# A change to a kernel

A Trainium2 kernel in Tile. Each change is traced through the code before it is run; then its result is given, and at the end why.

## The inputs

From the reference program:

~~~python
D_MODEL = 1024
BATCH = 1
SEQ = 512
DEPTH = 1
N_HEADS = 16
HEAD_DIM = 64
N_KV = 4
GROUP = N_HEADS // N_KV
ROPE_DIM = HEAD_DIM // 4
ROPE_THETA = 500000.0
CMP_BLOCK = 32
CMP_STRIDE = 16
CMP_HIDDEN = 4 * HEAD_DIM
SEL_BLOCK = 64
SEL_TOPK = 16
WINDOW = 512
Q_BLOCK = 128
CONV_DIM = D_MODEL
CONV_WIDTH = 31
D_FF = ((8 * D_MODEL // 3 + 255) // 256) * 256
EPS = 1e-6
kernel_name = "hybrid_nsa_conformer_gated_block"
SPLIT_SIZES = [N_HEADS * HEAD_DIM] + [N_KV * HEAD_DIM] * 6 + [3 * N_HEADS, CONV_DIM, CONV_DIM, D_MODEL, D_MODEL]
IN_COLS = sum(SPLIT_SIZES)
_first_inputs = setup_inputs
_narrow_inputs = setup_inputs
~~~

The reference program's inputs, by name, type and shape:

~~~text
x: float32 [1, 512, 1024]
positions: int32 [1, 512]
norm_mix_g: float32 [1024]
w_in: float32 [1024, 6704]
cmp_k_pos: float32 [32, 64]
cmp_k_w1: float32 [2048, 256]
cmp_k_w2: float32 [256, 64]
cmp_v_pos: float32 [32, 64]
cmp_v_w1: float32 [2048, 256]
cmp_v_w2: float32 [256, 64]
conv_w: float32 [31, 1, 1024]
conv_b: float32 [1024]
conv_norm_g: float32 [1024]
conv_norm_b: float32 [1024]
w_conv_out: float32 [1024, 1024]
b_conv_out: float32 [1024]
w_out: float32 [1024, 1024]
norm_ffn_g: float32 [1024]
w_ffn_gate: float32 [1024, 2816]
w_ffn_up: float32 [1024, 2816]
w_ffn_down: float32 [2816, 1024]
norm_final_g: float32 [1024]
~~~

## The kernel

This version passes the check below.

~~~python
import math
from contextlib import ExitStack
import concourse.bass as bass
import concourse.tile as tile
from concourse import mybir
from concourse._compat import with_exitstack
from concourse.masks import make_identity
F32 = mybir.dt.float32
F32R = mybir.dt.float32r
BF = mybir.dt.bfloat16
I32 = mybir.dt.int32
AF = mybir.ActivationFunctionType
OP = mybir.AluOpType
AX = mybir.AxisListType
PSUM = bass.MemoryType.PSUM
D = 1024
S = 512
KT = D // 128
NT = S // 128
DFF = 2816
FT = DFF // 128
TAPS = 31
NCMP = 32
THETA = 500000.0
EPS = 1e-6
NEG = -1e30
TWO_PI = 2.0 * math.pi
C_Q, C_KC, C_VC, C_KS, C_VS, C_KW, C_VW = 0, 1024, 1280, 1536, 1792, 2048, 2304
C_GN, C_UA, C_UB, C_GA, C_GC = 2560, 2608, 3632, 4656, 5680
@with_exitstack
def hybrid_block(
    ctx: ExitStack,
    tc: tile.TileContext,
    x, positions, norm_mix_g, w_in,
    cmp_k_pos, cmp_k_w1, cmp_k_w2, cmp_v_pos, cmp_v_w1, cmp_v_w2,
    conv_w, conv_b, conv_norm_g, conv_norm_b, w_conv_out, b_conv_out,
    w_out, norm_ffn_g, w_ffn_gate, w_ffn_up, w_ffn_down, norm_final_g,
    out,
):
    nc = tc.nc
    x2 = x.rearrange("b s d -> (b s) d")
    o2 = out.rearrange("b s d -> (b s) d")
    cp = ctx.enter_context(tc.tile_pool(name="const", bufs=1))
    wp = ctx.enter_context(tc.tile_pool(name="weights", bufs=3))
    ap = ctx.enter_context(tc.tile_pool(name="acts", bufs=16))
    psum_a = ExitStack()
    ps = psum_a.enter_context(tc.tile_pool(name="ps", bufs=1, space=PSUM))
    bstack = ExitStack()
    bp = bstack.enter_context(tc.tile_pool(name="mid", bufs=16))
    kp = bstack.enter_context(tc.tile_pool(name="keys", bufs=4))
    astack = ExitStack()
    pa = astack.enter_context(tc.tile_pool(name="att", bufs=1))
    def acts(name, dt=F32):
        return ap.tile([128, S], dt, name=name, tag="A")
    def mid(name):
        return bp.tile([128, 544], F32, name=name, tag="B")
    phase = {"early": True, "n": 0, "lo_dve": False}
    def dense(name):
        tag = "dense"
        if phase["early"]:
            phase["n"] += 1
            tag = ("dense", "sc")[phase["n"] % 2]
        return ps.tile([128, 512], F32, name=name, tag=tag, bufs=2 if tag == "dense" else 3)
    def scp(name):
        return ps.tile([128, 512], F32, name=name, tag="sc", bufs=3)
    def trp(name):
        return ps.tile([128, 512], F32, name=name, tag="tr", bufs=2)
    idn = cp.tile([128, 128], F32, name="idn")
    make_identity(nc, idn)
    idb = cp.tile([128, 128], BF, name="idb")
    nc.vector.tensor_copy(idb, idn)
    ones = cp.tile([128, 128], F32, name="ones")
    nc.vector.memset(ones, 1.0 / D)
    half = cp.tile([128, 4], F32, name="half")
    nc.vector.memset(half, -0.5)
    epsc = cp.tile([128, 1], F32, name="epsc")
    nc.vector.memset(epsc, EPS)
    def rstd_of(ss, n):
        r = cp.tile([128, n], F32, name="rstd", tag="rstd", bufs=4)
        nc.vector.tensor_scalar(r, ss, 1.0 / D, EPS, op0=OP.mult, op1=OP.add)
        nc.gpsimd.tensor_tensor(r, r, half[:, :n], op=OP.pow)
        return r
    xt, hs = [], []
    for t in range(NT):
        xx = pa.tile([128, 1056], F32, name=f"x{t}", tag="S4", bufs=4)
        nc.sync.dma_start(xx[:, :D], x2[t * 128:(t + 1) * 128, :])
        xt.append(xx)
    vst = cp.tile([48, 128], F32, name="vst")
    vecs = [norm_mix_g, conv_b, conv_norm_g, conv_norm_b, b_conv_out, norm_ffn_g]
    for i, v in enumerate(vecs):
        nc.scalar.dma_start(vst[8 * i:8 * i + 8, :], v.rearrange("(a p) -> a p", p=128))
    pst = cp.tile([4, 128], I32, name="pst")
    nc.scalar.dma_start(pst, positions.rearrange("b (a p) -> (b a) p", p=128))
    cst = cp.tile([124, 2, 128], F32, name="cst")
    nc.scalar.dma_start(
        cst, conv_w.rearrange("j o (a p) -> (j o a) p", p=128).rearrange("(u r) p -> r u p", r=124))
    pv0 = trp("tvec")
    nc.tensor.transpose(pv0[:, :48], vst, idn[:48, :48])
    vec = cp.tile([128, 6, 8], F32, name="vec")
    nc.vector.tensor_copy(vec.rearrange("p a b -> p (a b)"), pv0[:, :48])
    g_mix, cb, lng, lnb, bco, g_ffn = (vec[:, i, :] for i in range(6))
    for t in range(NT):
        ss = cp.tile([128, 1], F32, name="ss", tag="ss", bufs=4)
        sq = pa.tile([128, D], BF, name="xsq", tag="pt", bufs=5)
        h = xt[t]
        nc.scalar.activation(sq[:, :D], h[:, :D], AF.Square, accum_out=ss)
        r = rstd_of(ss, 1)
        nc.vector.tensor_scalar(h[:, :D], h[:, :D], r, None, op0=OP.mult)
        hs.append(h)
    hT_hi, hT_lo = [], []
    for k in range(KT):
        p = trp(f"hT{k}")
        for t in range(NT):
            nc.tensor.transpose(p[:, t * 128:(t + 1) * 128], hs[t][:, k * 128:(k + 1) * 128], idn)
        hi, lo = acts(f"hThi{k}", F32R), acts(f"hTlo{k}", F32R)
        nc.scalar.activation(hi, p, AF.Copy, scale=g_mix[:, k:k + 1])
        nc.vector.scalar_tensor_tensor(lo, p, g_mix[:, k:k + 1], hi.bitcast(F32),
                                       op0=OP.mult, op1=OP.subtract)
        hT_hi.append(hi)
        hT_lo.append(lo)
    pc0 = trp("tcw")
    for u in range(2):
        nc.tensor.transpose(pc0[:, u * 124:(u + 1) * 124], cst[:, u, :], idn[:124, :124])
    cw = cp.tile([128, TAPS, 8], F32, name="cw")
    nc.vector.tensor_copy(cw.rearrange("p a b -> p (a b)"), pc0[:, :248])
    psf = cp.tile([4, 128], F32, name="psf")
    nc.vector.tensor_copy(psf, pst)
    pp0 = trp("tpos")
    nc.tensor.transpose(pp0[:, :4], psf, idn[:4, :4])
    post = cp.tile([128, NT], F32, name="post")
    nc.vector.tensor_copy(post, pp0[:, :4])
    inv = cp.tile([128, 8], F32, name="inv")
    for i in range(8):
        nc.vector.memset(inv[:, i:i + 1], float(THETA ** (-(2.0 * i) / 16.0)))
    ang = cp.tile([128, NT, 8], F32, name="ang")
    nc.vector.tensor_tensor(ang, post[:, :, None].to_broadcast([128, NT, 8]),
                            inv[:, None, :].to_broadcast([128, NT, 8]), op=OP.mult)
    MAGIC = 12582912.0
    kq = cp.tile([128, NT, 8], F32, name="kq")
    nc.vector.tensor_scalar(kq, ang, 1.0 / TWO_PI, None, op0=OP.mult)
    nc.vector.tensor_scalar(kq, kq, MAGIC, None, op0=OP.add)
    nc.vector.tensor_scalar(kq, kq, MAGIC, None, op0=OP.subtract)
    rest = TWO_PI
    for bits in (7, 15, 24, None):
        if bits is None:
            part = rest
        else:
            q = 2.0 ** (bits - 3)
            part = math.floor(rest * q) / q if bits < 24 else math.floor(rest * 2.0 ** 23) / 2.0 ** 23
        rest -= part
        nc.vector.scalar_tensor_tensor(ang, kq, -part, ang, op0=OP.mult, op1=OP.add)
    nc.vector.tensor_scalar(ang, ang, 3.1415925, -3.1415925, op0=OP.min, op1=OP.max)
    sn = cp.tile([128, NT, 8], F32, name="sn")
    cs = cp.tile([128, NT, 8], F32, name="cs")
    nc.scalar.activation(sn, ang, AF.Sin)
    nc.scalar.activation(cs, ang, AF.Sin, scale=0.5)
    nc.vector.tensor_mul(cs, cs, cs)
    nc.vector.tensor_scalar(cs, cs, -2.0, 1.0, op0=OP.mult, op1=OP.add)
    rope = []
    for j, sc in enumerate((1.0, 0.125)):
        c2 = cp.tile([128, NT, 2, 8], F32, name=f"c2{j}")
        nc.vector.tensor_scalar(c2, cs[:, :, None, :].to_broadcast([128, NT, 2, 8]), sc, None, op0=OP.mult)
        ns = cp.tile([128, NT, 8], F32, name=f"ns{j}")
        nc.vector.tensor_scalar(ns, sn, -sc, None, op0=OP.mult)
        sp = cp.tile([128, NT, 8], F32, name=f"sp{j}")
        nc.vector.tensor_scalar(sp, sn, sc, None, op0=OP.mult)
        rope.append((c2.rearrange("p t a b -> p t (a b)"), ns, sp))
    mdiag = cp.tile([128, 288], BF, name="mdiag")
    nc.gpsimd.memset(mdiag, 0.0)
    for b in range(2):
        v = mdiag[:, 160 * b:160 * b + 128]
        nc.gpsimd.affine_select(out=v, in_=v, pattern=[[-1, 128]], compare_op=OP.is_ge, fill=NEG,
                                base=0, channel_multiplier=1)
    mcmp = []
    for i in range(NT):
        m = mdiag[:, 128:160] if i == 0 else cp.tile([128, NCMP], BF, name=f"mcmp{i}")
        if i:
            nc.gpsimd.memset(m, 0.0)
        nc.gpsimd.affine_select(out=m, in_=m, pattern=[[-16, NCMP]], compare_op=OP.is_ge, fill=NEG,
                                base=128 * i - 31, channel_multiplier=1)
        mcmp.append(m)
    valid = cp.tile([128, 1], F32, name="valid")
    nc.gpsimd.memset(valid, 1.0)
    nc.gpsimd.affine_select(out=valid, in_=valid, pattern=[[0, 1]], compare_op=OP.is_ge, fill=0.0,
                            base=-31, channel_multiplier=1)
    def wload(src, k0, nk, c0, ncol):
        raw = wp.tile([128, 4, 256], F32, name="wr", tag="wr", bufs=3)
        nc.sync.dma_start(raw[:, :nk, :ncol],
                          src[k0 * 128:(k0 + nk) * 128, c0:c0 + ncol].rearrange("(k p) n -> p k n", p=128))
        hi = wp.tile([128, 4, 256], F32R, name="wh", tag="wh")
        lo = wp.tile([128, 4, 256], F32R, name="wl", tag="wl")
        nc.scalar.copy(hi[:, :nk, :ncol], raw[:, :nk, :ncol])
        eng = nc.vector if phase["lo_dve"] else nc.gpsimd
        eng.tensor_sub(lo[:, :nk, :ncol], raw[:, :nk, :ncol], hi[:, :nk, :ncol].bitcast(F32))
        return hi, lo
    def mm3(o, lh, ll, rh, rl, first, last):
        nc.tensor.matmul(o, lh, rh, start=first, stop=False, skip_group_check=True)
        nc.tensor.matmul(o, lh, rl, start=False, stop=False, skip_group_check=True)
        nc.tensor.matmul(o, ll, rh, start=False, stop=last, skip_group_check=True)
    def chan_g(src, c0, act_hi, act_lo, evac, ncol=256):
        nm_ = (ncol + 127) // 128
        p = [dense("pch") for _ in range(nm_)]
        for kh in range(2):
            wh, wl = wload(src, 4 * kh, 4, c0, ncol)
            for m in range(nm_):
                w = min(128, ncol - 128 * m)
                sl = slice(128 * m, 128 * m + w)
                for kk in range(4):
                    k = 4 * kh + kk
                    mm3(p[m][:w, :], wh[:, kk, sl], wl[:, kk, sl], act_hi[k], act_lo[k], k == 0, k == KT - 1)
                if kh:
                    evac(m, p[m])
            yield
    def tok_g(src, c0, act_hi, act_lo, evac, tts=(0, 1, 2, 3)):
        p = [dense("ptk") for _ in range(len(tts) // 2)]
        for kh in range(2):
            wh, wl = wload(src, 4 * kh, 4, c0, 256)
            for n, t in enumerate(tts):
                o = p[n // 2][:, 256 * (n % 2):256 * (n % 2) + 256]
                sl = slice(128 * t, 128 * t + 128)
                for kk in range(4):
                    k = 4 * kh + kk
                    mm3(o, act_hi[k][:, sl], act_lo[k][:, sl], wh[:, kk, :], wl[:, kk, :],
                        k == 0 and n % 2 == 0, k == KT - 1)
                if kh and n % 2:
                    evac(tts[n - 1], p[n // 2].rearrange("p (j c) -> p j c", j=2))
            yield
    def chan(*a, **k):
        for _ in chan_g(*a, **k):
            pass
    def tok(*a, **k):
        for _ in tok_g(*a, **k):
            pass
    zs = []
    for c in range(4):
        sg = []
        def ev_b(m, p):
            s = pa.tile([128, S], F32, name="sig", tag="S2", bufs=2)
            nc.scalar.activation(s, p, AF.Sigmoid)
            sg.append(s)
        def ev_a(m, p):
            z = mid("z")
            nc.vector.memset(z[:, 0:TAPS - 1], 0.0)
            nc.vector.tensor_mul(z[:, TAPS - 1:TAPS - 1 + S], p, sg[m])
            zs.append(z)
        chan(w_in, C_UB + 256 * c, hT_hi, hT_lo, ev_b)
        chan(w_in, C_UA + 256 * c, hT_hi, hT_lo, ev_a)
    gate = cp.tile([128, NT, 48], F32, name="gate")
    def ev_gn(m, p):
        s = pa.tile([128, S], F32, name="gns", tag="S2", bufs=2)
        nc.scalar.activation(s[:64, :], p[:64, :], AF.Sigmoid)
        q = trp("tgn")
        for t in range(NT):
            nc.tensor.transpose(q[:, 64 * t:64 * t + 64], s[:64, 128 * t:128 * t + 128], idn[:64, :64])
        nc.vector.tensor_copy(gate, q[:, :256].rearrange("p (t c) -> p t c", c=64)[:, :, :48])
        nc.vector.tensor_scalar(gate[:, 0, 0:16], gate[:, 0, 0:16], valid, None, op0=OP.mult)
    chan(w_in, C_GN, hT_hi, hT_lo, ev_gn, ncol=64)
    def rope_rows(p, u, tab, nh, dst):
        c2, ns, sp = rope[tab]
        pv = p.rearrange("p j (h d) -> p j h d", d=64)
        tb = lambda a, n: a[:, u:u + 2, None, :].to_broadcast([128, 2, nh, n])
        A = pa.tile([128, 2, nh, 16], F32, name="ropeA", tag="ropeA", bufs=1)
        B = pa.tile([128, 2, nh, 16], F32, name="ropeB", tag="ropeB", bufs=1)
        nc.vector.tensor_tensor(A, pv[:, :, :, 0:16], tb(c2, 16), op=OP.mult)
        nc.vector.tensor_tensor(B[:, :, :, 0:8], pv[:, :, :, 8:16], tb(ns, 8), op=OP.mult)
        nc.vector.tensor_tensor(B[:, :, :, 8:16], pv[:, :, :, 0:8], tb(sp, 8), op=OP.mult)
        dst(A, B)
    ktile = [kp.tile([128, 1056], F32R, name=f"kst{g}", tag="K") for g in range(4)]
    def key_blk(j, b):
        o = 544 + 128 * j if b else 128 * (3 - j)
        return slice(o, o + 128)
    def roped_tokens(c0, evT):
        tiles = []
        def ev(u, p):
            kd = pa.tile([128, 2, 4, 64], F32, name="kd", tag="pt", bufs=5)
            nc.scalar.copy(kd[:, :, :, 16:64], p.rearrange("p j (h d) -> p j h d", d=64)[:, :, :, 16:64])
            def dst(A, B):
                nc.vector.tensor_add(kd[:, :, :, 0:16], A, B)
            rope_rows(p, u, 0, 4, dst)
            tiles.append(kd)
        tok(w_in, c0, hT_hi, hT_lo, ev)
        for gp in range(2):
            q = trp("tk")
            for t in range(NT):
                src = tiles[t // 2][:, t % 2, 2 * gp:2 * gp + 2, :].rearrange("p g d -> p (g d)")
                nc.tensor.transpose(q[:, 128 * t:128 * t + 128], src, idn)
            evT(gp, q)
    def plain_tokens(c0, ev):
        tok(w_in, c0, hT_hi, hT_lo, ev)
    def cmp_raw(c0, roped):
        raw = [pa.tile([128, S], F32, name="kcraw", tag="q", bufs=8) for _ in range(2)]
        def evT(gp, q):
            for gg in range(2):
                v = q[64 * gg:64 * gg + 64, :].rearrange("p (u a) -> p a u", a=2)
                for a in range(2):
                    nc.scalar.copy(raw[gp][64 * a:64 * a + 64, 256 * gg:256 * gg + 256], v[:, a, :])
        if roped:
            roped_tokens(c0, evT)
            return raw
        tiles = []
        def ev(u, p):
            kd = pa.tile([128, 2, 4, 64], F32, name="kd", tag="pt", bufs=5)
            nc.scalar.copy(kd.rearrange("p j h d -> p j (h d)"), p)
            tiles.append(kd)
        tok(w_in, c0, hT_hi, hT_lo, ev)
        for gp in range(2):
            q = trp("tv")
            for t in range(NT):
                src = tiles[t // 2][:, t % 2, 2 * gp:2 * gp + 2, :].rearrange("p g d -> p (g d)")
                nc.tensor.transpose(q[:, 128 * t:128 * t + 128], src, idn)
            evT(gp, q)
        return raw
    def cmp_prep(raw, pos, w2):
        pstg = pa.tile([16, 128], F32, name="pstg", tag="pstg", bufs=1)
        nc.scalar.dma_start(pstg, pos.rearrange("(j a) d -> j (a d)", a=2))
        pp = trp("tposc")
        nc.tensor.transpose(pp[:, :16], pstg, idn[:16, :16])
        pt = pa.tile([128, 16], F32, name="cpos", tag="cpos", bufs=1)
        nc.vector.tensor_copy(pt, pp[:, :16])
        w2t = pa.tile([128, 2, 64], F32, name="w2t", tag="w2t", bufs=1)
        nc.scalar.dma_start(w2t, w2.rearrange("(k p) n -> p k n", p=128))
        parts = []
        for ab in range(2):
            tmp = pa.tile([128, 1024], F32, name="kctmp", tag="qd", bufs=2)
            hi = pa.tile([128, 1056], F32R, name="kchi", tag="S4", bufs=4)
            lo = pa.tile([128, 1056], F32R, name="kclo", tag="S4", bufs=4)
            for gp in range(2):
                nc.vector.tensor_tensor(tmp[:, 512 * gp:512 * gp + 512].rearrange("p (n j) -> p n j", j=8),
                                        raw[gp].rearrange("p (n j) -> p n j", j=8),
                                        pt[:, None, 8 * ab:8 * ab + 8].to_broadcast([128, 64, 8]), op=OP.add)
            nc.scalar.copy(hi[:, :1024], tmp)
            nc.vector.tensor_sub(lo[:, :1024], tmp, hi[:, :1024].bitcast(F32))
            if ab:
                nc.vector.memset(hi[:, 1024:1032].bitcast(F32), 0.0)
                nc.vector.memset(lo[:, 1024:1032].bitcast(F32), 0.0)
            parts.append((hi, lo))
        return parts, w2t
    def cmp_mlp(prep, w1, finish):
        parts, w2t = prep
        hp = scp("phid")
        for ab in range(2):
            hi, lo = parts[ab]
            for q4 in range(2):
                wh, wl = wload(w1, 8 * ab + 4 * q4, 4, 0, 256)
                for kk in range(4):
                    j = 4 * q4 + kk
                    o = j + 8 * ab
                    mm3(hp[:, :256], hi[:, o:o + 1017:8], lo[:, o:o + 1017:8], wh[:, kk, :], wl[:, kk, :],
                        ab == 0 and j == 0, ab == 1 and j == 7)
        hid = pa.tile([128, 256], F32, name="hid", tag="pt", bufs=5)
        nc.scalar.activation(hid, hp[:, :256], AF.Silu)
        tp = trp("thid")
        for kk in range(2):
            nc.tensor.transpose(tp[:, 128 * kk:128 * kk + 128], hid[:, 128 * kk:128 * kk + 128], idn)
        finish(tp, w2t)
    def fin_k(tp, w2t):
        hT = pa.tile([128, 2, 128], F32, name="hTk", tag="pt", bufs=5)
        nc.vector.tensor_copy(hT.rearrange("p a b -> p (a b)"), tp[:, :256])
        o = trp("pkc")
        for kk in range(2):
            nc.tensor.matmul(o[:64, :128], w2t[:, kk, :], hT[:, kk, :], start=(kk == 0), stop=(kk == 1))
        for g in range(4):
            sl = slice(32 * g, 32 * g + 32)
            nc.scalar.copy(ktile[g][0:64, 512:544], o[:64, sl])
            nc.vector.tensor_sub(ktile[g][64:128, 512:544], o[:64, sl], ktile[g][0:64, 512:544].bitcast(F32))
    vcmp = pa.tile([128, 4, 128], F32R, name="vcmp")
    nc.gpsimd.memset(vcmp.bitcast(F32), 0.0)
    def fin_v(tp, w2t):
        hT = pa.tile([128, 2, 4, 2, 32], F32, name="hTv", tag="pt", bufs=5)
        tv = tp[:, :256].rearrange("p (k g n) -> p k g n", k=2, g=4)
        for kk in range(2):
            nc.vector.tensor_copy(hT[:, kk], tv[:, kk, :, None, :].to_broadcast([128, 4, 2, 32]))
        o = trp("pvc")
        for g in range(4):
            for kk in range(2):
                nc.tensor.matmul(o[:64, 64 * g:64 * g + 64], hT[:, kk, g].rearrange("p a n -> p (a n)"),
                                 w2t[:, kk, :], start=(kk == 0), stop=(kk == 1))
        ov = o[:64, :256].rearrange("p (g d) -> p g d", d=64)
        nc.scalar.copy(vcmp[0:64, :, 0:64], ov)
        nc.vector.tensor_sub(vcmp[0:64, :, 64:128], ov, vcmp[0:64, :, 0:64].bitcast(F32))
    def keys(c0, b):
        def evT(gp, q):
            for gg in range(2):
                r = slice(64 * gg, 64 * gg + 64)
                r2 = slice(64 - 64 * gg, 128 - 64 * gg)
                K = ktile[2 * gp + gg]
                if b:
                    nc.scalar.copy(K[r, 544:1056], q[r, :])
                    nc.vector.tensor_sub(K[r2, 544:1056], q[r, :], K[r, 544:1056].bitcast(F32))
                else:
                    for j in range(NT):
                        js = slice(128 * j, 128 * j + 128)
                        kb = key_blk(j, 0)
                        nc.scalar.copy(K[r, kb], q[r, js])
                        nc.vector.tensor_sub(K[r2, kb], q[r, js], K[r, kb].bitcast(F32))
        roped_tokens(c0, evT)
    def values(c0, b):
        vt = pa.tile([128, NT, 4, 2, 64], F32R, name=f"v{b}")
        def ev(u, p):
            for j in range(2):
                pj = p[:, j, :].rearrange("p (g d) -> p g d", d=64)
                nc.scalar.copy(vt[:, u + j, :, 0, :], pj)
                nc.vector.tensor_sub(vt[:, u + j, :, 1, :], pj, vt[:, u + j, :, 0, :].bitcast(F32))
        plain_tokens(c0, ev)
        return vt
    raw_k = cmp_raw(C_KC, True)
    raw_v = cmp_raw(C_VC, False)
    prep_k = cmp_prep(raw_k, cmp_k_pos, cmp_k_w2)
    keys(C_KS, 0)
    keys(C_KW, 1)
    cmp_mlp(prep_k, cmp_k_w1, fin_k)
    prep_v = cmp_prep(raw_v, cmp_v_pos, cmp_v_w2)
    vals = [values(C_VS, 0)]
    cmp_mlp(prep_v, cmp_v_w1, fin_v)
    vals.append(values(C_VW, 1))
    def query_dense(g, qd):
        def ev(u, p):
            d = pa.tile([128, 2, 4, 2, 64], F32, name="qd", tag="qd", bufs=2)
            pv = p.rearrange("p j (h d) -> p j h d", d=64)
            for j in range(2):
                nc.scalar.activation(d[:, j, :, :, 16:64],
                                     pv[:, j, :, None, 16:64].to_broadcast([128, 4, 2, 48]), AF.Copy, scale=0.125)
            def dst(A, B):
                for j in range(2):
                    nc.vector.tensor_tensor(d[:, j, :, :, 0:16], A[:, j, :, None, :].to_broadcast([128, 4, 2, 16]),
                                            B[:, j, :, None, :].to_broadcast([128, 4, 2, 16]), op=OP.add)
            rope_rows(p, u, 1, 4, dst)
            qd.append(d)
        return tok_g(w_in, C_Q + 256 * g, hT_hi, hT_lo, ev)
    def query_split(qd, pr):
        res = []
        for h in (2 * pr, 2 * pr + 1):
            t4 = trp("tq")
            for t in range(NT):
                nc.tensor.transpose(t4[:, 128 * t:128 * t + 128],
                                    qd[t // 2][:, t % 2, h].rearrange("p a d -> p (a d)"), idn)
            hi = pa.tile([128, S], F32R, name="qhi", tag="q", bufs=8)
            lo = pa.tile([128, S], F32R, name="qlo", tag="q", bufs=8)
            nc.scalar.copy(hi, t4)
            nc.vector.tensor_sub(lo, t4, hi.bitcast(F32))
            res.append((hi, lo))
        return res
    pcs = []
    for j in range(2):
        t_ = pa.tile([128, 256], F32R, name=f"pc{j}")
        nc.gpsimd.memset(t_.bitcast(F32), 0.0)
        pcs.append(t_)
    cnt = [0]
    def unit(g, qs, i, att, pr):
        tsl = slice(128 * i, 128 * i + 128)
        Dn = cp.tile([128, 3, 2], F32, name="Dn", tag="Dn", bufs=3)
        Ps = []
        dg = mdiag[:, 0:128]
        s0, w1 = 128 * (3 - i), 544 + 128 * (i + 1)
        sblk, wblk = key_blk(i, 0), key_blk(i, 1)
        if i == 0:
            banks = [(384, 672, [(384, 672, mdiag)], [(1, 384, 512), (0, 512, 544), (2, 544, 672)])]
        elif i < 3:
            banks = [(s0, 544, [(sblk.start, sblk.stop, dg), (512, 544, mcmp[i])], [(1, s0, 512), (0, 512, 544)]),
                     (544, w1, [(wblk.start, wblk.stop, dg)], [(2, 544, w1)])]
        else:
            banks = [(0, 512, [(0, 128, dg)], [(1, 0, 512)]),
                     (544, 1056, [(wblk.start, wblk.stop, dg)], [(2, 544, 1056)]),
                     (512, 768, [(512, 544, mcmp[i])], [(0, 512, 544)])]
        anchor = None
        for hh in range(2):
            qh, ql = qs[hh]
            K = ktile[g]
            nm = cp.tile([128, 3], F32, name="nm", tag="nm", bufs=4)
            P = pa.tile([128, 1056], F32, name="P", tag="S4", bufs=4)
            for (a, e, masks, branches) in banks:
                sc = scp("sc")
                first = nc.tensor.matmul(sc[:, :e - a], qh[:, tsl], K[:, a:e], start=True, stop=False)
                anchor = anchor or first
                nc.tensor.matmul(sc[:, :e - a], ql[:, tsl], K[:, a:e], start=False, stop=False)
                for mi, (ma_, me, mt) in enumerate(masks):
                    nc.tensor.matmul(sc[:, ma_ - a:me - a], idb, mt, start=False, stop=(mi == len(masks) - 1))
                for (b, ba, be) in branches:
                    nc.vector.tensor_reduce(out=nm[:, b:b + 1], in_=sc[:, ba - a:be - a], axis=AX.X, op=OP.max,
                                            negate=True)
                for (b, ba, be) in branches:
                    nc.scalar.activation(P[:, ba:be], sc[:, ba - a:be - a], AF.Exp, bias=nm[:, b:b + 1],
                                         accum_out=Dn[:, b, hh:hh + 1])
            Ps.append(P)
        R = cp.tile([128, 3, 2], F32, name="R", tag="R", bufs=3)
        nc.vector.reciprocal(R.rearrange("p a b -> p (a b)"), Dn.rearrange("p a b -> p (a b)"))
        h0 = 4 * g + 2 * pr
        gv = gate[:, i, :].rearrange("p (b h) -> p b h", b=3)[:, :, h0:h0 + 2]
        nc.vector.tensor_mul(R, R, gv)
        for hh in range(2):
            P = Ps[hh]
            for (b, ba, be) in ((1, s0, 512), (2, 544, w1), (0, 512, 544)):
                if b == 2:
                    nc.gpsimd.tensor_tensor(P[:, ba:be], P[:, ba:be],
                                            R[:, b, hh:hh + 1].to_broadcast([128, be - ba]), op=OP.mult)
                else:
                    nc.vector.tensor_scalar(P[:, ba:be], P[:, ba:be], R[:, b, hh:hh + 1], None, op0=OP.mult)
        pv = ps.tile([128, 256], F32, name="pv", tag="pv", bufs=1)
        for j in range(i + 1):
            t4 = trp("tP")
            for b in range(2):
                for hh in range(2):
                    nc.tensor.transpose(t4[:, 256 * b + 128 * hh:256 * b + 128 * hh + 128], Ps[hh][:, key_blk(j, b)], idn)
            ph = pa.tile([128, S], F32R, name="pth", tag="pt", bufs=5)
            pl = pa.tile([128, S], F32R, name="ptl", tag="pt", bufs=5)
            nc.scalar.copy(ph, t4)
            nc.vector.tensor_sub(pl, t4, ph.bitcast(F32))
            for b in range(2):
                lh = vals[b][:, j, g].rearrange("p a d -> p (a d)")
                nc.tensor.matmul(pv, lh, ph[:, 256 * b:256 * b + 256], start=(j == 0 and b == 0), stop=False)
                nc.tensor.matmul(pv, lh, pl[:, 256 * b:256 * b + 256], start=False, stop=False)
        t4 = trp("tPc")
        for hh in range(2):
            nc.tensor.transpose(t4[:32, 128 * hh:128 * hh + 128], Ps[hh][:, 512:544], idn)
        pc = pcs[cnt[0] % 2]
        cnt[0] += 1
        nc.scalar.copy(pc[0:32, :], t4[:32, :256])
        nc.vector.tensor_sub(pc[32:64, :], t4[:32, :256], pc[0:32, :].bitcast(F32))
        nc.tensor.matmul(pv, vcmp[:, g, :], pc, start=False, stop=True)
        tmp = pa.tile([64, 256], F32, name="pvt", tag="pvt", bufs=1)
        nc.scalar.copy(tmp, pv[64:128, :])
        for hh in range(2):
            nc.vector.tensor_add(att[64 * hh:64 * hh + 64, tsl], pv[0:64, 128 * hh:128 * hh + 128],
                                 tmp[:, 128 * hh:128 * hh + 128])
        return anchor.ins
    def tanh_tiles(c0, dst):
        def ev(m, p):
            nc.scalar.activation(dst[m], p, AF.Tanh, scale=0.5)
        return chan_g(w_in, c0, hT_hi, hT_lo, ev)
    cts = [None] * 8
    def conv_pair(c0):
        for c in (c0, c0 + 1):
            cts[c] = mid(f"ct{c}")
        for j in range(TAPS):
            for c in (c0, c0 + 1):
                z, a = zs[c], cts[c][:, :S]
                if j == 0:
                    nc.vector.tensor_scalar(a, z[:, 0:S], cw[:, 0, c:c + 1], cb[:, c:c + 1], op0=OP.mult, op1=OP.add)
                else:
                    nc.vector.scalar_tensor_tensor(a, z[:, j:j + S], cw[:, j, c:c + 1], a, op0=OP.mult, op1=OP.add)
    def colsum(srcs):
        acc = pa.tile([128, S], F32, name="acc", tag="acc", bufs=1)
        nc.gpsimd.tensor_add(acc, srcs[0], srcs[1])
        for s_ in srcs[2:]:
            nc.gpsimd.tensor_add(acc, acc, s_)
        p = trp("pstat")
        nc.tensor.matmul(p, ones, acc, start=True, stop=True)
        return p
    def conv_norm():
        mean = colsum([c[:, :S] for c in cts])
        acc = pa.tile([128, S], F32, name="acc2", tag="acc", bufs=1)
        for c in range(8):
            cc = cts[c][:, :S]
            nc.vector.tensor_sub(cc, cc, mean)
        for c in range(8):
            cc = cts[c][:, :S]
            if c == 0:
                nc.scalar.activation(acc, cc, AF.Square)
            else:
                sq = pa.tile([128, S], F32, name="sq", tag="S2", bufs=2)
                nc.scalar.activation(sq, cc, AF.Square)
                nc.gpsimd.tensor_add(acc, acc, sq)
        var = trp("pvar")
        nc.tensor.matmul(var, ones, acc, start=True, stop=True)
        rs = pa.tile([128, S], F32, name="rs", tag="acc", bufs=1)
        nc.scalar.activation(rs, var, AF.Sqrt, bias=epsc)
        nc.vector.reciprocal(rs, rs)
        for c in range(8):
            cc = cts[c][:, :S]
            nc.vector.tensor_mul(cc, cc, rs)
        for c in range(8):
            cc = cts[c][:, :S]
            nc.scalar.activation(cc, cc, AF.Silu, scale=lng[:, c:c + 1], bias=lnb[:, c:c + 1])
    for c in range(4):
        conv_pair(2 * c)
    ma, gcs = [], []
    phase["early"] = False
    def gc_tiles():
        kt_ = kp.tile([128, 1056], F32, name="gc", tag="K")
        dst = [kt_[:, 0:512], kt_[:, 512:1024]]
        n = len(gcs)
        gcs.extend(dst)
        return tanh_tiles(C_GC + 128 * n, dst)
    qds = {0: []}
    for _ in query_dense(0, qds[0]):
        pass
    qs = {(0, 0): query_split(qds[0], 0), (0, 1): query_split(qds[0], 1)}
    work = []
    anchors = {}
    def fill(n):
        if work and n >= 0:
            with tc.issue_after(anchors[n]):
                while work:
                    try:
                        next(work[0])
                        break
                    except StopIteration:
                        work.pop(0)
    LAG = 1
    for g in range(4):
        gts = [mid("gt") for _ in range(2)]
        work.append(tanh_tiles(C_GA + 256 * g, [t_[:, :S] for t_ in gts]))
        if g < 3:
            qds[g + 1] = []
            work.append(query_dense(g + 1, qds[g + 1]))
        if g:
            work.append(gc_tiles())
        for pr in range(2):
            if g and pr == 0:
                qs[g, 0] = query_split(qds[g], 0)
            att = pa.tile([128, S], F32, name="att", tag="S2", bufs=2)
            for i in range(NT):
                n = 8 * g + 4 * pr + i
                anchors[n] = unit(g, qs[g, pr], i, att, pr)
                fill(n - LAG)
                if g and pr == 0 and i == 1:
                    qs[g, 1] = query_split(qds[g], 1)
            m = gts[pr]
            nc.vector.scalar_tensor_tensor(m[:, :S], m[:, :S], 1.0, att, op0=OP.add, op1=OP.mult)
            ma.append(m)
        if g == 0:
            conv_norm()
    work.append(gc_tiles())
    while work:
        fill(31)
    astack.close()
    phase["lo_dve"] = True
    tstack = ExitStack()
    xp = tstack.enter_context(tc.tile_pool(name="res", bufs=1, side="right"))
    x1 = [xp.tile([128, D], F32, name=f"x1_{t}") for t in range(NT)]
    ystack = ExitStack()
    yp = ystack.enter_context(tc.tile_pool(name="tail", bufs=1, side="right"))
    y_hi, y_lo = [], []
    for c in range(8):
        cc = cts[c][:, :S]
        hi = yp.tile([128, S], F32R, name=f"yh{c}")
        lo = yp.tile([128, S], F32R, name=f"yl{c}")
        nc.scalar.copy(hi, cc)
        nc.vector.tensor_sub(lo, cc, hi.bitcast(F32))
        y_hi.append(hi)
        y_lo.append(lo)
    m_hi, m_lo = [], []
    for c in range(4):
        def ev(m, p, c=c):
            ch = 2 * c + m
            cv = yp.tile([128, S], F32, name="cv", tag="cv", bufs=2)
            nc.scalar.activation(cv, p, AF.Identity, bias=bco[:, ch:ch + 1])
            nc.vector.scalar_tensor_tensor(cv, gcs[ch], 1.0, cv, op0=OP.add, op1=OP.mult)
            nc.vector.tensor_add(cv, cv, ma[ch][:, :S])
            hi, lo = acts(f"mhi{ch}", F32R), acts(f"mlo{ch}", F32R)
            nc.scalar.copy(hi, cv)
            nc.vector.tensor_sub(lo, cv, hi.bitcast(F32))
            m_hi.append(hi)
            m_lo.append(lo)
        chan(w_conv_out, 256 * c, y_hi, y_lo, ev)
    for t in range(NT):
        nc.sync.dma_start(x1[t], x2[t * 128:(t + 1) * 128, :])
    h2_hi = [None] * KT
    h2_lo = [None] * KT
    for th in range(2):
        for c in range(4):
            def ev(u, p, c=c):
                for j in range(2):
                    xs = x1[u + j][:, 256 * c:256 * c + 256]
                    nc.vector.scalar_tensor_tensor(xs, p[:, j, :], 0.5, xs, op0=OP.mult, op1=OP.add)
            tok(w_out, 256 * c, m_hi, m_lo, ev, tts=(2 * th, 2 * th + 1))
        hh = []
        for t in (2 * th, 2 * th + 1):
            ss = cp.tile([128, 1], F32, name="ss", tag="ss", bufs=4)
            h = yp.tile([128, D], F32, name="h2", tag="h2", bufs=2)
            nc.scalar.activation(h, x1[t], AF.Square, accum_out=ss)
            r = rstd_of(ss, 1)
            nc.vector.tensor_scalar(h, x1[t], r, None, op0=OP.mult)
            hh.append(h)
        for k in range(KT):
            if th == 0:
                h2_hi[k], h2_lo[k] = acts(f"h2hi{k}", F32R), acts(f"h2lo{k}", F32R)
            p = trp("th2")
            for j in range(2):
                nc.tensor.transpose(p[:, 128 * j:128 * j + 128], hh[j][:, 128 * k:128 * k + 128], idn)
            sl = slice(256 * th, 256 * th + 256)
            nc.scalar.activation(h2_hi[k][:, sl], p[:, :256], AF.Copy, scale=g_ffn[:, k:k + 1])
            nc.vector.scalar_tensor_tensor(h2_lo[k][:, sl], p[:, :256], g_ffn[:, k:k + 1],
                                           h2_hi[k][:, sl].bitcast(F32), op0=OP.mult, op1=OP.subtract)
    ystack.close()
    bstack.close()
    psum_a.close()
    fp = ctx.enter_context(tc.tile_pool(name="ffn", bufs=1))
    ps2 = ctx.enter_context(tc.tile_pool(name="ps2", bufs=4, space=PSUM))
    a_hi = [fp.tile([128, S], F32R, name=f"ahi{f}") for f in range(FT)]
    a_lo = [fp.tile([128, S], F32R, name=f"alo{f}") for f in range(FT)]
    gfin = fp.tile([128, D], F32, name="gfin")
    nc.scalar.dma_start(gfin, norm_final_g[None, :].to_broadcast([128, D]))
    for c in range(DFF // 256):
        halves = ((0, 256), (256, 512)) if c == 0 else ((0, 512),)
        wg = [wload(w_ffn_gate, 4 * kh, 4, 256 * c, 256) for kh in range(2)]
        sgs = []
        for m in range(2):
            p = ps2.tile([128, 512], F32, name="pg", tag="dense", bufs=6)
            for (n0, n1) in halves:
                for k in range(KT):
                    wh, wl = wg[k // 4]
                    sl = slice(128 * m, 128 * m + 128)
                    mm3(p[:, n0:n1], wh[:, k % 4, sl], wl[:, k % 4, sl], h2_hi[k][:, n0:n1], h2_lo[k][:, n0:n1],
                        k == 0, k == KT - 1)
            s_ = fp.tile([128, S], F32, name="sil", tag="sil", bufs=3)
            nc.scalar.activation(s_, p, AF.Silu)
            sgs.append(s_)
        wu = [wload(w_ffn_up, 4 * kh, 4, 256 * c, 256) for kh in range(2)]
        for m in range(2):
            f = 2 * c + m
            p = ps2.tile([128, 512], F32, name="pu", tag="dense", bufs=6)
            for k in range(KT):
                wh, wl = wu[k // 4]
                sl = slice(128 * m, 128 * m + 128)
                mm3(p, wh[:, k % 4, sl], wl[:, k % 4, sl], h2_hi[k], h2_lo[k], k == 0, k == KT - 1)
            s_ = sgs[m]
            nc.vector.tensor_mul(s_, p, s_)
            nc.scalar.copy(a_hi[f], s_)
            nc.vector.tensor_sub(a_lo[f], s_, a_hi[f].bitcast(F32))
    sums = fp.tile([128, NT, 4], F32, name="sums")
    for c in range(4):
        pd = [ps2.tile([128, 512], F32, name=f"pd{u}", tag="dense", bufs=6) for u in range(2)]
        for k0 in range(0, FT, 4):
            nk = min(4, FT - k0)
            wh, wl = wload(w_ffn_down, k0, nk, 256 * c, 256)
            for t in range(NT):
                o = pd[t // 2][:, 256 * (t % 2):256 * (t % 2) + 256]
                sl = slice(128 * t, 128 * t + 128)
                for kk in range(nk):
                    k = k0 + kk
                    first = k == 0 and t % 2 == 0
                    nc.tensor.matmul(o, a_hi[k][:, sl], wh[:, kk, :], start=first, stop=False, skip_group_check=True)
                    nc.tensor.matmul(o, a_hi[k][:, sl], wl[:, kk, :], start=False, stop=False, skip_group_check=True)
                    nc.tensor.matmul(o, a_lo[k][:, sl], wh[:, kk, :], start=False, stop=(k == FT - 1),
                                     skip_group_check=True)
        for t in range(NT):
            o = pd[t // 2][:, 256 * (t % 2):256 * (t % 2) + 256]
            xs = x1[t][:, 256 * c:256 * c + 256]
            nc.vector.tensor_add(xs, o, xs)
            sq = fp.tile([128, 256], F32, name="sqf", tag="sqf", bufs=2)
            nc.scalar.activation(sq, xs, AF.Square, accum_out=sums[:, t, c:c + 1])
    for t in range(NT):
        ss = cp.tile([128, 1], F32, name="ss", tag="ss", bufs=4)
        nc.vector.reduce_sum(out=ss, in_=sums[:, t, :], axis=AX.X)
        r = rstd_of(ss, 1)
        nc.vector.scalar_tensor_tensor(x1[t], x1[t], r, gfin, op0=OP.mult, op1=OP.mult)
        nc.sync.dma_start(o2[t * 128:(t + 1) * 128, :], x1[t])
    tstack.close()
_INS = ['x', 'positions', 'norm_mix_g', 'w_in', 'cmp_k_pos', 'cmp_k_w1', 'cmp_k_w2', 'cmp_v_pos', 'cmp_v_w1',
        'cmp_v_w2', 'conv_w', 'conv_b', 'conv_norm_g', 'conv_norm_b', 'w_conv_out', 'b_conv_out', 'w_out',
        'norm_ffn_g', 'w_ffn_gate', 'w_ffn_up', 'w_ffn_down', 'norm_final_g']
_OUTS = [((1, 512, 1024), 'float32')]
def kernel(**inputs):
    import numpy as _np
    import concourse.bacc as _bacc
    from concourse.bass_utils import run_bass_kernel_spmd as _run
    nc = _bacc.Bacc("TRN2", target_bir_lowering=False, num_devices=1)
    arrays, args = {}, []
    for name in _INS:
        a = _np.ascontiguousarray(_np.asarray(inputs[name]))
        arrays[f"in_{name}_dram"] = a
        args.append(nc.dram_tensor(f"in_{name}_dram", a.shape, mybir.dt.from_np(a.dtype), kind="ExternalInput").ap())
    for i, (shape, dtype) in enumerate(_OUTS):
        dt = mybir.dt.from_np(_np.dtype(dtype))
        args.append(nc.dram_tensor(f"out_{i}_dram", shape, dt, kind="ExternalOutput").ap())
    with tile.TileContext(nc) as tc:
        hybrid_block(tc, *args)
    r = _run(nc, [arrays], core_ids=[0])
    return r.results[0]["out_0_dram"]
~~~

## The check

Each version is built for the chip and then run in the instruction-level simulator with its race detector on. The run must end, and the outputs must be finite and agree with the reference within bounds. A version can fail by a data race, a semaphore race, a deadlock, NaN or inf, wrong values, a read of memory that it has not written, or a refusal by the build. The simulator fills memory that was never written with NaN and refuses most reads of bytes that still belong to an earlier tile. Tile gives a tile its slot at its first write; tiles of one tag take their slots in the order in which the code first writes them, while other ready work may be reordered; a deadlock over slots is found when the kernel is built. The race detector takes semaphore waits and drains, with what follows from them, as order. Queue order serves between TensorE's matmuls and transposes, except in the row-tile case below; on another engine it does not order a compute instruction's write after an earlier compute instruction's read, whatever the distance. It also counts as data races, when nothing orders them, two engines on one PSUM bank and 32-partition quadrant, reads included; two matmuls from different row tiles of one tiling mode into one bank and quadrant; and two Pool instructions in which different Q7 cores both read or both write the same 16 partitions, the cores being counted from each operand's start partition. A wait on an engine's compute instruction covers its earlier compute instructions. Most reads of SBUF or PSUM bytes last written under another tensor's name are refused, padding included.

## Change 1, to the kernel above

~~~diff
--- before.py
+++ after.py
@@ -46,14 +46,14 @@
     psum_a = ExitStack()
     ps = psum_a.enter_context(tc.tile_pool(name="ps", bufs=1, space=PSUM))
     bstack = ExitStack()
-    bp = bstack.enter_context(tc.tile_pool(name="mid", bufs=16))
+    bp = bstack.enter_context(tc.tile_pool(name="mid", bufs=8))
     kp = bstack.enter_context(tc.tile_pool(name="keys", bufs=4))
     astack = ExitStack()
     pa = astack.enter_context(tc.tile_pool(name="att", bufs=1))
     def acts(name, dt=F32):
         return ap.tile([128, S], dt, name=name, tag="A")
-    def mid(name):
-        return bp.tile([128, 544], F32, name=name, tag="B")
+    def mid(name, tag="Z"):
+        return bp.tile([128, 544 if tag == "Z" else S], F32, name=name, tag=tag)
     phase = {"early": True, "n": 0, "lo_dve": False}
     def dense(name):
         tag = "dense"
@@ -82,7 +82,7 @@
         return r
     xt, hs = [], []
     for t in range(NT):
-        xx = pa.tile([128, 1056], F32, name=f"x{t}", tag="S4", bufs=4)
+        xx = pa.tile([128, 1056], F32, name=f"x{t}", tag="S4", bufs=6)
         nc.sync.dma_start(xx[:, :D], x2[t * 128:(t + 1) * 128, :])
         xt.append(xx)
     vst = cp.tile([48, 128], F32, name="vst")
@@ -184,7 +184,7 @@
     nc.gpsimd.affine_select(out=valid, in_=valid, pattern=[[0, 1]], compare_op=OP.is_ge, fill=0.0,
                             base=-31, channel_multiplier=1)
     def wload(src, k0, nk, c0, ncol):
-        raw = wp.tile([128, 4, 256], F32, name="wr", tag="wr", bufs=3)
+        raw = wp.tile([128, 4, 256], F32, name="wr", tag="wr", bufs=2)
         nc.sync.dma_start(raw[:, :nk, :ncol],
                           src[k0 * 128:(k0 + nk) * 128, c0:c0 + ncol].rearrange("(k p) n -> p k n", p=128))
         hi = wp.tile([128, 4, 256], F32R, name="wh", tag="wh")
@@ -235,7 +235,7 @@
     for c in range(4):
         sg = []
         def ev_b(m, p):
-            s = pa.tile([128, S], F32, name="sig", tag="S2", bufs=2)
+            s = pa.tile([128, S], F32, name="sig", tag="pt", bufs=5)
             nc.scalar.activation(s, p, AF.Sigmoid)
             sg.append(s)
         def ev_a(m, p):
@@ -247,7 +247,7 @@
         chan(w_in, C_UA + 256 * c, hT_hi, hT_lo, ev_a)
     gate = cp.tile([128, NT, 48], F32, name="gate")
     def ev_gn(m, p):
-        s = pa.tile([128, S], F32, name="gns", tag="S2", bufs=2)
+        s = pa.tile([128, S], F32, name="gns", tag="pt", bufs=5)
         nc.scalar.activation(s[:64, :], p[:64, :], AF.Sigmoid)
         q = trp("tgn")
         for t in range(NT):
@@ -322,8 +322,8 @@
         parts = []
         for ab in range(2):
             tmp = pa.tile([128, 1024], F32, name="kctmp", tag="qd", bufs=2)
-            hi = pa.tile([128, 1056], F32R, name="kchi", tag="S4", bufs=4)
-            lo = pa.tile([128, 1056], F32R, name="kclo", tag="S4", bufs=4)
+            hi = pa.tile([128, 1056], F32R, name="kchi", tag="S4", bufs=6)
+            lo = pa.tile([128, 1056], F32R, name="kclo", tag="S4", bufs=6)
             for gp in range(2):
                 nc.vector.tensor_tensor(tmp[:, 512 * gp:512 * gp + 512].rearrange("p (n j) -> p n j", j=8),
                                         raw[gp].rearrange("p (n j) -> p n j", j=8),
@@ -446,7 +446,7 @@
         nc.gpsimd.memset(t_.bitcast(F32), 0.0)
         pcs.append(t_)
     cnt = [0]
-    def unit(g, qs, i, att, pr):
+    def unit(g, qs, i, m, pr):
         tsl = slice(128 * i, 128 * i + 128)
         Dn = cp.tile([128, 3, 2], F32, name="Dn", tag="Dn", bufs=3)
         Ps = []
@@ -467,7 +467,7 @@
             qh, ql = qs[hh]
             K = ktile[g]
             nm = cp.tile([128, 3], F32, name="nm", tag="nm", bufs=4)
-            P = pa.tile([128, 1056], F32, name="P", tag="S4", bufs=4)
+            P = pa.tile([128, 1056], F32, name="P", tag="S4", bufs=6)
             for (a, e, masks, branches) in banks:
                 sc = scp("sc")
                 first = nc.tensor.matmul(sc[:, :e - a], qh[:, tsl], K[:, a:e], start=True, stop=False)
@@ -517,11 +517,13 @@
         nc.scalar.copy(pc[0:32, :], t4[:32, :256])
         nc.vector.tensor_sub(pc[32:64, :], t4[:32, :256], pc[0:32, :].bitcast(F32))
         nc.tensor.matmul(pv, vcmp[:, g, :], pc, start=False, stop=True)
+        att = pa.tile([128, 128], F32, name="att", tag="att", bufs=2)
         tmp = pa.tile([64, 256], F32, name="pvt", tag="pvt", bufs=1)
         nc.scalar.copy(tmp, pv[64:128, :])
         for hh in range(2):
-            nc.vector.tensor_add(att[64 * hh:64 * hh + 64, tsl], pv[0:64, 128 * hh:128 * hh + 128],
+            nc.vector.tensor_add(att[64 * hh:64 * hh + 64, :], pv[0:64, 128 * hh:128 * hh + 128],
                                  tmp[:, 128 * hh:128 * hh + 128])
+        nc.vector.scalar_tensor_tensor(m[:, tsl], m[:, tsl], 1.0, att, op0=OP.add, op1=OP.mult)
         return anchor.ins
     def tanh_tiles(c0, dst):
         def ev(m, p):
@@ -530,7 +532,7 @@
     cts = [None] * 8
     def conv_pair(c0):
         for c in (c0, c0 + 1):
-            cts[c] = mid(f"ct{c}")
+            cts[c] = mid(f"ct{c}", "C")
         for j in range(TAPS):
             for c in (c0, c0 + 1):
                 z, a = zs[c], cts[c][:, :S]
@@ -538,41 +540,42 @@
                     nc.vector.tensor_scalar(a, z[:, 0:S], cw[:, 0, c:c + 1], cb[:, c:c + 1], op0=OP.mult, op1=OP.add)
                 else:
                     nc.vector.scalar_tensor_tensor(a, z[:, j:j + S], cw[:, j, c:c + 1], a, op0=OP.mult, op1=OP.add)
-    def colsum(srcs):
-        acc = pa.tile([128, S], F32, name="acc", tag="acc", bufs=1)
-        nc.gpsimd.tensor_add(acc, srcs[0], srcs[1])
-        for s_ in srcs[2:]:
-            nc.gpsimd.tensor_add(acc, acc, s_)
-        p = trp("pstat")
-        nc.tensor.matmul(p, ones, acc, start=True, stop=True)
-        return p
-    def conv_norm():
-        mean = colsum([c[:, :S] for c in cts])
-        acc = pa.tile([128, S], F32, name="acc2", tag="acc", bufs=1)
-        for c in range(8):
-            cc = cts[c][:, :S]
-            nc.vector.tensor_sub(cc, cc, mean)
-        for c in range(8):
-            cc = cts[c][:, :S]
-            if c == 0:
-                nc.scalar.activation(acc, cc, AF.Square)
-            else:
-                sq = pa.tile([128, S], F32, name="sq", tag="S2", bufs=2)
-                nc.scalar.activation(sq, cc, AF.Square)
+    norm = {}
+    def conv_norm(stage):
+        cc = [c[:, :S] for c in cts]
+        if stage == 0:
+            acc = pa.tile([128, S], F32, name="acc", tag="acc", bufs=1)
+            nc.gpsimd.tensor_add(acc, cc[0], cc[1])
+            for c in range(2, 8):
+                nc.gpsimd.tensor_add(acc, acc, cc[c])
+            norm["sum"] = acc
+        elif stage == 1:
+            p = trp("pstat")
+            nc.tensor.matmul(p, ones, norm["sum"], start=True, stop=True)
+            mean = pa.tile([128, S], F32, name="mean", tag="acc", bufs=1)
+            nc.scalar.copy(mean, p)
+            for c in range(8):
+                nc.vector.tensor_sub(cc[c], cc[c], mean)
+        elif stage == 2:
+            acc = pa.tile([128, S], F32, name="acc2", tag="acc", bufs=1)
+            nc.scalar.activation(acc, cc[0], AF.Square)
+            for c in range(1, 8):
+                sq = pa.tile([128, S], F32, name="sq", tag="pt", bufs=5)
+                nc.scalar.activation(sq, cc[c], AF.Square)
                 nc.gpsimd.tensor_add(acc, acc, sq)
-        var = trp("pvar")
-        nc.tensor.matmul(var, ones, acc, start=True, stop=True)
-        rs = pa.tile([128, S], F32, name="rs", tag="acc", bufs=1)
-        nc.scalar.activation(rs, var, AF.Sqrt, bias=epsc)
-        nc.vector.reciprocal(rs, rs)
-        for c in range(8):
-            cc = cts[c][:, :S]
-            nc.vector.tensor_mul(cc, cc, rs)
-        for c in range(8):
-            cc = cts[c][:, :S]
-            nc.scalar.activation(cc, cc, AF.Silu, scale=lng[:, c:c + 1], bias=lnb[:, c:c + 1])
-    for c in range(4):
-        conv_pair(2 * c)
+            norm["sum"] = acc
+        elif stage == 3:
+            p = trp("pvar")
+            nc.tensor.matmul(p, ones, norm["sum"], start=True, stop=True)
+            rs = pa.tile([128, S], F32, name="rs", tag="acc", bufs=1)
+            nc.scalar.activation(rs, p, AF.Sqrt, bias=epsc)
+            nc.vector.reciprocal(rs, rs)
+            norm["rs"] = rs
+        elif stage == 4:
+            for c in range(8):
+                nc.vector.tensor_mul(cc[c], cc[c], norm["rs"])
+            for c in range(8):
+                nc.scalar.activation(cc[c], cc[c], AF.Silu, scale=lng[:, c:c + 1], bias=lnb[:, c:c + 1])
     ma, gcs = [], []
     phase["early"] = False
     def gc_tiles():
@@ -585,6 +588,8 @@
     for _ in query_dense(0, qds[0]):
         pass
     qs = {(0, 0): query_split(qds[0], 0), (0, 1): query_split(qds[0], 1)}
+    for c in range(3):
+        conv_pair(2 * c)
     work = []
     anchors = {}
     def fill(n):
@@ -597,29 +602,32 @@
                     except StopIteration:
                         work.pop(0)
     LAG = 1
+    gts = {0: [mid("gt") for _ in range(2)]}
+    for _ in tanh_tiles(C_GA, [t_[:, :S] for t_ in gts[0]]):
+        pass
     for g in range(4):
-        gts = [mid("gt") for _ in range(2)]
-        work.append(tanh_tiles(C_GA + 256 * g, [t_[:, :S] for t_ in gts]))
         if g < 3:
             qds[g + 1] = []
             work.append(query_dense(g + 1, qds[g + 1]))
+            gts[g + 1] = [mid("gt") for _ in range(2)]
+            work.append(tanh_tiles(C_GA + 256 * (g + 1), [t_[:, :S] for t_ in gts[g + 1]]))
         if g:
             work.append(gc_tiles())
         for pr in range(2):
             if g and pr == 0:
                 qs[g, 0] = query_split(qds[g], 0)
-            att = pa.tile([128, S], F32, name="att", tag="S2", bufs=2)
+            m = gts[g][pr]
+            ma.append(m)
             for i in range(NT):
                 n = 8 * g + 4 * pr + i
-                anchors[n] = unit(g, qs[g, pr], i, att, pr)
+                anchors[n] = unit(g, qs[g, pr], i, m, pr)
                 fill(n - LAG)
+                if n == 3:
+                    conv_pair(6)
+                if n in (8, 10, 11, 14, 15):
+                    conv_norm((8, 10, 11, 14, 15).index(n))
                 if g and pr == 0 and i == 1:
                     qs[g, 1] = query_split(qds[g], 1)
-            m = gts[pr]
-            nc.vector.scalar_tensor_tensor(m[:, :S], m[:, :S], 1.0, att, op0=OP.add, op1=OP.mult)
-            ma.append(m)
-        if g == 0:
-            conv_norm()
     work.append(gc_tiles())
     while work:
         fill(31)
~~~

### Trace

1. Hunks.
- `mid` pool: `bufs=8`, two tags. "Z" is [128,544] for z and gt; "C" is [128,512] for ct.
- Tag "S4" goes from 4 to 6 slots (x, kchi, kclo, P).
- Tag "wr" goes from 3 to 2 slots.
- `sig`, `gns` and `sq` move from "S2" to "pt" (5 slots); "S2" disappears.
- `unit` takes `m`, allocates `att` [128,128] with 2 slots, and gates `m[:, tsl]` in place.
- `conv_norm` is cut into five stages; `mean` is now copied to an SBUF tile of tag "acc".
- `conv_pair(0,2,4)` moves after the group-0 query split; `conv_pair(6)` runs after unit 3.
- gt tiles of group 0 are filled before the loop; those of group g+1 go on `work` behind `query_dense(g + 1)`.

2. Space, per partition, while `att` is open.
- mid: before 16×2176 = 34816; after 8×2176 + 8×2048 = 33792; change −1024.
- S4: +2×4224 = +8448.
- wr: −4096.
- S2: −2×2048 = −4096.
- att: +2×512 = +1024.
- "pt" stays sized at 2048 (`xsq` is 1024 bf16; `sig` and `sq` are 512 fp32).
The net is +256 bytes, so the growth is small and the full sum is skipped. PSUM tags are unchanged: dense 2, sc 3, tr 2, pv 1.

3. Tag "Z": can every gt tile get a slot? z0..z7 fill the 8 slots. `conv_pair(0)`, `(2)`, `(4)` are the last readers of z0..z5 and write only tag "C", which holds exactly ct0..ct7. They wait on `cw`, `cb` and z, all produced earlier. So six slots come free: gts[0] takes two, gts[1] two, gts[2] two. gts[3] needs z6 and z7, freed by `conv_pair(6)` after unit 3, which needs only ct6 and ct7 slots. The live total at the end is 8 gt tiles, kept until the `ma[ch]` reads. No cycle forms, because no conv instruction waits on a gt tile.

4. The `fill` schedule. Each generator yields twice (kh = 0, 1), and the evacuation is traced in the second `next`. On `StopIteration` the generator is popped and the `while` continues with the next one, so every call traces one half. `fill(n - 1)` acts for n ≥ 1.
- g=0, work = [Q1, T1]: n=1 Q1a, n=2 Q1b, n=3 T1a, n=4 T1b, n=5 empties the list.
- g=1, work = [Q2, T2, GC0]: n=8, 9 Q2; n=10, 11 T2; n=12, 13 GC0; n=14 empties.
- g=2: n=16, 17 Q3; n=18, 19 T3; n=20, 21 GC1.
- g=3: n=24, 25 GC2; the last GC is traced by `fill(31)`.

5. Is `m` written before `unit` reads it? `ev` writes `dst[m]`, which is `t_[:, :S]`, all 512 columns, for both tiles at kh=1. gts[0] is traced before unit 0, gts[1] at n=4 (first read n=8), gts[2] at n=11 (n=16), gts[3] at n=19 (n=24). `m[:, tsl]` for i = 0..3 covers columns 0:512, each block gated once, giving (tanh+1)·att as before. Columns 512:544 of a gt tile are never read: the tail uses `ma[ch][:, :S]`. `ma` is appended in the order g, pr, so channel 2g+pr is kept.

6. The new `att` tile. The two `tensor_add` lines write partitions 0:64 and 64:128, all 128 columns, before the `scalar_tensor_tensor`. Its two SBUF inputs, `m[:, tsl]` and `att`, both start at partition 0, so the different-quadrant hazard in the Trainium skill's "VectorE: DVE Perf Modes" is not met. The Vector neighbours are the adds that produce `att`, a tracked read after write. The slot is released by that same instruction, which waits on those adds and on a gt tile from step 5.

7. Tag "qd", 2 slots: Q1's evacuation at n=2 needs the group-0 slots. `query_split(qds[0], 0)` and `(…, 1)` are both traced before the loop, so they are free. Q2's evacuation at n=9 needs the qds[1] slots, and `query_split(qds[1], 1)` is traced after `fill(8)` at n=9. This is the suspicion: a writer traced before the reader that frees its slot. In the old list T came first and Q's evacuation fell at n=11, after the split.

8. Following it. Q2b's matmuls fill two "dense" tiles; the evacuation on ScalarE waits for a qd slot. Both qds[1] tiles are released only after the transposes of `query_split(qds[1], 1)`. Those need a "tr" slot, and their copies need "q" slots (8). At that time qs[0,0] and qs[0,1] held 8 slots; qs[1,0] took the four of qs[0,0]; qs[0,1] is released after unit 7. So the split needs nothing from Q2. Tile gives a slot at the first write and may reorder other ready work, so the split can be scheduled ahead of the waiting evacuation. Does an order within a tag bind them? The Q2 evacuation first-writes tags qd, ropeA and ropeB; the split first-writes tr and q. `tok_g`'s `ev` uses no `trp`. The sets are disjoint. `issue_after(anchors[8])` only puts Q2's TensorE work behind unit 8's first matmul. With `ropeA`/`ropeB` at 1 slot, A and B wait for d, which arrives after the split. The cycle does not close. The same holds at n=17 for Q3.

9. Tag "acc", 1 slot: acc (stage 0), mean, acc2, rs. `mean`'s write waits for the matmul reading acc, and the copy depends on that matmul anyway. acc2 waits for the eight `tensor_sub` reads of `mean`; rs waits for the pvar matmul. The chain is linear, and stages run at n = 8, 10, 11, 14, 15, in order, after `conv_pair(6)` at n=3. `ones` carries 1/D, so values are unchanged. GpSimd touches only SBUF operands starting at partition 0, and `nc.scalar.copy(mean, p)` reads PSUM legally.

10. Tag "pt". `sig`: two live per c, released by `ev_a`'s multiply, five slots. `xsq` is released after its write. `sq` at n=11 is released by the GpSimd add, which needs acc2, hence stage 1 only; later pth/ptl tiles queue behind seven sq writes without a cycle. `gns` is written and read on rows 0:64 only.

11. Tag "wr" at 2 slots: raw is released by its own copy and subtract, which need wh/wl slots (3 each). In the FFN, wg holds two, wu[0] takes the third, and wu[1] waits for the gate matmuls traced earlier. GC0 needs a "K" slot, ktile[0], free after unit 7.

12. Weighing. Every new read has a prior full write, the slot counts fit, and the arithmetic is unchanged. The riskiest new access is the `qd` write at n=9, traced before `qs[g, 1] = query_split(qds[g], 1)`; it closes because that split uses only tr and q slots already releasable. Remaining risks are the scheduler committing that order badly and the 256 added bytes. The forecast is a pass.

Verdict before the run: it passes the check (chance of passing: 66 in 100).

### Result

The version passed the check.

## Why change 1 passed

A near version read memory that it had not written, or went out of bounds:

~~~text
RuntimeError: Attempt to read data for sbuf tensor gt_2302 (id: 279) accessed memory that's potentially conflicting with
  - z_406 (line 56, id: 80)
~~~

From that version to this one:

~~~diff
--- before.py
+++ after.py
@@ -603,10 +603,13 @@
                         work.pop(0)
     LAG = 1
+    gts = {0: [mid("gt") for _ in range(2)]}
+    for _ in tanh_tiles(C_GA, [t_[:, :S] for t_ in gts[0]]):
+        pass
     for g in range(4):
-        gts = [mid("gt") for _ in range(2)]
-        work.append(tanh_tiles(C_GA + 256 * g, [t_[:, :S] for t_ in gts]))
         if g < 3:
             qds[g + 1] = []
             work.append(query_dense(g + 1, qds[g + 1]))
+            gts[g + 1] = [mid("gt") for _ in range(2)]
+            work.append(tanh_tiles(C_GA + 256 * (g + 1), [t_[:, :S] for t_ in gts[g + 1]]))
         if g:
             work.append(gc_tiles())
@@ -614,5 +617,5 @@
             if g and pr == 0:
                 qs[g, 0] = query_split(qds[g], 0)
-            m = gts[pr]
+            m = gts[g][pr]
             ma.append(m)
             for i in range(NT):
~~~

The change moves the gating into `unit`: `scalar_tensor_tensor(m[:, tsl], m[:, tsl], 1.0, att, ...)` now reads a gt tile from unit 0 on. In the original kernel that read stood after the four units of a `pr`, so it came behind the Tanh write.

The deciding rule comes from the code: `fill(n - LAG)` traces half a generator after unit n, nothing after unit 0, and `chan_g` evacuates only under `if kh:`. Tile tracks dependencies in traced order, so a read traced before the write does not wait for it.

In the near version `tanh_tiles` for group 0 was first on `work`, so its Tanh was traced after unit 2, and units 0, 1 and 2 read `gts[0]` ahead of it. gt shares tag "Z" with z, so the bytes were still z's. The message says this, `gt_2302` against `z_406`; the reader is likely unit 0's gating instruction.

This version drains `for _ in tanh_tiles(C_GA, ...)` before the loop and queues `gts[g + 1]` one group early: written after units 4, 11 and 19, first read in units 8, 16 and 24 through `m = gts[g][pr]`. The pass is a simulator result; the chip is not run.

The trace in hindsight. Steps 4 and 5 decided it: the recounted `fill` schedule puts each gt write (before unit 0, then n=4, 11, 19) ahead of its first read (n=0, 8, 16, 24), the order that the near version broke. Step 12 named the `qd` write at n=9 as the riskiest access; the near run points to the gt read in `unit`. Step 8 rested on Tile scheduling `query_split(qds[g], 1)` ahead of the waiting evacuation, and step 2 skipped the full space sum. The result settles both: the build found no slot deadlock, and the 256 added bytes fit.

To carry over. When a read of a tile moves earlier and the tile's writer sits in a generator drained piece by piece, count the drain calls by hand and check that the write is traced before the first read, starting with the first trip, where a lag traces nothing.
